# A change to a kernel

A Trainium2 kernel in Tile for eight cores. Each change is traced through the code before it is run; then its result is given, and at the end why.

## The inputs

From the reference program:

~~~python
D_MODEL = 1024
BATCH = 1
SEQ = 2048
DEPTH = 1
DEC_BATCH = 1
DEC_SEQ = 256
PAST_LEN = 128
HEAD_DIM = D_MODEL // 16
N_HEADS = 8
N_KV_HEADS = 2
GQA_GROUP = N_HEADS // N_KV_HEADS
WINDOW = 128
BLOCK = 128
N_FOURIER_GROUPS = 4
FOURIER_GROUP_WIDTH = D_MODEL // 16
N_MEM = 256
N_MEM_HEADS = 4
ATTN_WIDTH = N_HEADS * HEAD_DIM
KV_WIDTH = N_KV_HEADS * HEAD_DIM
FOURIER_WIDTH = N_FOURIER_GROUPS * FOURIER_GROUP_WIDTH
MEM_WIDTH = N_MEM_HEADS * HEAD_DIM
MIX_WIDTH = ATTN_WIDTH + FOURIER_WIDTH + MEM_WIDTH
IN_WIDTH = ATTN_WIDTH + 2 * KV_WIDTH + FOURIER_WIDTH + MEM_WIDTH
D_FF = 4 * D_MODEL
EPS = 1e-6
NEG_INF = -1e30
kernel_name = "hymba_style_window_gqa_fnet_memory_encoder"
_drawn_inputs = setup_float32
def setup_float32(seed: int = 0) -> dict:
    key = jax.random.key(0)
    ks = jax.random.split(key, 16)
    f32 = jnp.float32
    def gain(k, shape):
        return 1.0 + 0.02 * jax.random.normal(k, shape, f32)
    return {
        'x_prompt': jax.random.normal(ks[0], (BATCH, SEQ, D_MODEL), f32),
        'x_sample': jax.random.normal(ks[1], (DEC_BATCH, DEC_SEQ, D_MODEL), f32),
        'mem_prompt': jax.random.normal(ks[2], (BATCH, N_MEM, D_MODEL), f32),
        'mem_sample': jax.random.normal(ks[3], (DEC_BATCH, N_MEM, D_MODEL), f32),
        'g_mix': gain(ks[4], (DEPTH, D_MODEL)),
        'w_in': jax.random.normal(ks[5], (DEPTH, D_MODEL, IN_WIDTH), f32) * D_MODEL ** -0.5,
        'g_mem': gain(ks[6], (DEPTH, D_MODEL)),
        'w_mem_kv': jax.random.normal(ks[7], (DEPTH, D_MODEL, 2 * MEM_WIDTH), f32) * D_MODEL ** -0.5,
        'sinks': 0.5 * jax.random.normal(ks[8], (DEPTH, N_HEADS), f32),
        'g_grp': gain(ks[9], (DEPTH, MIX_WIDTH)),
        'w_out': jax.random.normal(ks[10], (DEPTH, MIX_WIDTH, D_MODEL), f32) * MIX_WIDTH ** -0.5,
        'g_ffn': gain(ks[11], (DEPTH, D_MODEL)),
        'w_ff1': jax.random.normal(ks[12], (DEPTH, D_MODEL, D_FF), f32) * D_MODEL ** -0.5,
        'w_ff2': jax.random.normal(ks[13], (DEPTH, D_FF, D_MODEL), f32) * D_FF ** -0.5,
        'g_final': gain(ks[14], (D_MODEL,)),
    }
def setup_float32(seed=0):
    import zlib
    import numpy as np
    out = dict(_drawn_inputs(seed))
    spreads = {}
    factors = {'g_mix': 2.911,
     'g_mem': 4.924,
     'sinks': 36.392,
     'g_grp': 3.672,
     'g_ffn': 3.72,
     'g_final': 8.228}
    for name, (base, spread) in spreads.items():
        noise = np.random.default_rng([zlib.crc32(name.encode()), seed]).standard_normal(out[name].shape)
        drawn = base * np.exp(spread * noise) if base else spread * noise
        out[name] = __import__('jax').numpy.asarray(drawn.astype(out[name].dtype))
    for name, factor in factors.items():
        out[name] = (out[name] * factor).astype(out[name].dtype)
    return out
def setup_inputs():
    return {k: jnp.asarray(v).astype(jnp.bfloat16) for k, v in setup_float32(0).items()}
~~~

## The kernel

This version passes the check below. Parts that the changes do not touch are left out, as marked.

~~~python
import numpy as np
import ml_dtypes
import concourse.bass as bass
from concourse import mybir
from concourse.masks import make_identity
BF = mybir.dt.bfloat16
F32 = mybir.dt.float32
AF = mybir.ActivationFunctionType
ALU = mybir.AluOpType
AX = mybir.AxisListType
NPBF = ml_dtypes.bfloat16
CORES = ("core_a", "core_b", "hbm")
EPS = 1e-6
NEG = -1e30
K = 1024
def input_shard_spec():
    return {
        "x_prompt": (None, CORES, None),
        "x_sample": (None, CORES, None),
        "mem_prompt": (None, CORES, None),
        "mem_sample": (None, CORES, None),
    }
def _tables():
    w = np.arange(64)
    n = np.arange(1024)
    dft = np.zeros((8, 128, 8, 2, 256), np.float32)
    for r in range(8):
        for par in range(2):
            k = 256 * r + 2 * np.arange(128) + par
            ang = 2 * np.pi * (np.outer(n, k) % 2048) / 2048.0
            cs = np.concatenate([np.cos(ang), np.sin(ang)], axis=1) / np.sqrt(2048.0)
            dft[r, :, :, par] = cs.reshape(8, 128, 256).transpose(1, 0, 2)
    dfts = np.zeros((8, 128, 2, 64), np.float32)
    ns = np.arange(256)
    for r in range(8):
        ang = 2 * np.pi * ((np.outer(ns, 32 * r + np.arange(32))) % 256) / 256.0
        cs = np.concatenate([np.cos(ang), np.sin(ang)], axis=1) / np.sqrt(256.0)
        dfts[r] = cs.reshape(2, 128, 64).transpose(1, 0, 2)
    angw = 2 * np.pi * (np.outer(w, w) % 64) / 64.0
    cw = np.zeros((128, 256), np.float32)
    for g in range(2):
        s = slice(64 * g, 64 * g + 64)
        cw[s, 64 * g:64 * g + 64] = np.cos(angw) / 8.0
        cw[s, 128 + 64 * g:128 + 64 * g + 64] = -np.sin(angw) / 8.0
    q = np.arange(128)[:, None]
    c = np.arange(128)[None, :]
    left = np.where(c >= q, -(q + 128.0 - c), NEG)
    cen = -np.abs(c - q).astype(np.float32)
    right = np.where(c <= q, -(128.0 + c - q), NEG)
    dist = np.zeros((8, 128, 5, 128), np.float32)
    for r in range(8):
        dist[r, :, 0] = left
        dist[r, :, 1] = left if r > 0 else NEG
        dist[r, :, 2] = cen
        dist[r, :, 3] = right
        dist[r, :, 4] = right if r < 7 else NEG
    bs = np.zeros((8, 128, 256), np.float32)
    for r in range(8):
        qi = 32 * r + np.arange(32)[:, None]
        ki = np.arange(256)[None, :]
        d = np.abs(ki - qi)
        bs[r] = np.tile(np.where(d <= 128, -d, NEG), (4, 1))
    stack = np.tile(np.eye(32, dtype=np.float32), (4, 1))
    misc = np.concatenate([cw, stack], axis=1)
    own = np.concatenate([dist.reshape(8, 128, 640), bs, dfts.reshape(8, 128, 128)], axis=2)
    f = lambda a: np.ascontiguousarray(a.astype(NPBF))
    return f(dft.reshape(8, 128, 4096)), f(own), f(misc)
class Lazy:
    def __init__(self, pool, tag, bufs, shape, dt, psum=False):
        self.pool, self.tag, self.bufs, self.shape, self.dt, self.psum = pool, tag, bufs, shape, dt, psum
        self.t = None
        self.uses = []
    def __call__(self):
        if self.t is None:
            self.t = self.pool.tile(list(self.shape), self.dt, name=self.tag, tag=self.tag, bufs=self.bufs)
        return self.t
class Sched:
    def __init__(self, t0):
        self.steps, self.writer, self.readers, self.t0 = [], {}, {}, t0
    def __call__(self, eng, fn, r=(), w=(), at=0.0, late=0):
        i = len(self.steps)
        deps = set()
        for k in r:
            if k in self.writer:
                deps.add(self.writer[k])
            if isinstance(k, Lazy) and k.psum:
                deps.update(self.readers.get(k, ()))
        for k in w:
            if k in self.writer:
                deps.add(self.writer[k])
            deps.update(self.readers.get(k, ()))
        for k in r:
            self.readers.setdefault(k, set()).add(i)
        for k in w:
            self.writer[k] = i
            self.readers[k] = set()
        tiles = {(k[0] if isinstance(k, tuple) else k) for k in (*r, *w)}
        tiles = [k for k in tiles if isinstance(k, Lazy)]
        for k in tiles:
            k.uses.append(i)
        self.steps.append((eng, fn, deps, tiles, at, i + late))
        return i
    def run(self):
        n = len(self.steps)
        end, start, who = [None] * n, [None] * n, [None] * n
        free = {}
        rings = {}
        todo = list(range(n))
        todo.sort(key=lambda i: self.steps[i][5])
        while todo:
            best = None
            for i in todo:
                eng, fn, deps, tiles, at, prio = self.steps[i]
                if any(end[d] is None for d in deps):
                    continue
                for e, dur in eng.items():
                    t = max(at, free.get(e, self.t0))
                    for d in deps:
                        t = max(t, end[d] + (0.0 if who[d] == e else 0.2))
                    ok = True
                    for k in tiles:
                        ring = rings.setdefault((k.pool, k.tag), [])
                        if k not in ring and len(ring) >= k.bufs:
                            old = ring[-k.bufs]
                            if any(end[u] is None for u in old.uses):
                                ok = False
                                break
                            t = max(t, max(end[u] for u in old.uses) + 0.2)
                    if not ok:
                        continue
                    key = (t, prio, t + dur)
                    if len(eng) > 1:
                        key = (t + 0.5 * dur - 0.5 * min(eng.values()), prio, t + dur)
                    if best is None or key < best[0]:
                        best = (key, i, e, t, dur)
            assert best is not None, "no step can go"
            _, i, e, t, dur = best
            start[i], end[i], who[i] = t, t + dur, e
            free[e] = t + dur
            for k in self.steps[i][3]:
                ring = rings[(k.pool, k.tag)]
                if k not in ring:
                    ring.append(k)
            todo.remove(i)
        self.end = max(end)
        for i in sorted(range(n), key=lambda i: (start[i], i)):
            self.steps[i][1](who[i])
def kernel(tc, ins, outs):
    nc = tc.nc
    t_dft, t_own, t_misc = _tables()
    d_dft = nc.inline_tensor(t_dft)
    d_own = nc.inline_tensor(t_own)
    d_misc = nc.inline_tensor(t_misc)
    pid = nc.partition_id()
    groups = [list(range(8))]
    x_p = ins["x_prompt"][0]
    x_s = ins["x_sample"][0]
    w_in = ins["w_in"][0].rearrange("(k p) n -> p k n", p=128)
    w_mem = ins["w_mem_kv"][0].rearrange("(k p) n -> p k n", p=128)
    w_out = ins["w_out"][0].rearrange("(k p) n -> p k n", p=128)
    w_ff1 = ins["w_ff1"][0].rearrange("(k p) n -> p k n", p=128)
    w_ff2 = ins["w_ff2"][0].rearrange("(k p) n -> p k n", p=128)
    from contextlib import ExitStack
    with ExitStack() as es:
        big = es.enter_context(tc.tile_pool(name="big", bufs=1))
        per = es.enter_context(tc.tile_pool(name="per", bufs=1))
        wk = es.enter_context(tc.tile_pool(name="wk", bufs=2))
        st = es.enter_context(tc.tile_pool(name="st", bufs=2))
        ps = es.enter_context(tc.tile_pool(name="ps", bufs=2, space=bass.MemoryType.PSUM))
        def bank(tag, name, shape=(128, 512), dt=F32):
            return ps.tile(list(shape), dt, name=name, tag=tag, bufs=2)
        es.enter_context(tc.manual_schedule())
        turn = [0]
        def any_bank(name, shape=(128, 512), dt=F32):
            turn[0] += 1
            return bank(("S", "T", "A", "F")[turn[0] % 4], name, shape, dt)
        def hold(load, after, why):
            tc.add_manual_dep(load.ins, after.ins.name,
                              mybir.DependencyInfo(mybir.DependencyClass.Sync, mybir.DependencyReason.DATA), reason=why)
        B = lambda kb: int(kb * 1024)
        wkvu = big.tile([128, 8, 512], BF, name="wkvu", offset=B(28))
        wqr = big.tile([128, 8, 512], BF, name="wqr", offset=B(36))
        wq = big.tile([128, 8, 512], BF, name="wq", offset=B(44))
        wqm = big.tile([128, 8, 256], BF, name="wqm", offset=B(52))
        wmm = big.tile([128, 8, 512], BF, name="wmm", offset=B(56))
        xm = big.tile([64, K], BF, name="xm", offset=B(64))
        identf = big.tile([128, 128], F32, name="identf", offset=B(66))
        onesf = big.tile([128, 128], F32, name="onesf", offset=B(66.5))
        diag = big.tile([128, 2, 128], F32, name="diag", offset=B(67))
        RB = big.tile([128, 352], F32, name="RB", offset=B(68))
        RBq = big.tile([128, 288], F32, name="RBq", offset=B(70))
        junk_s = big.tile([128, K], BF, name="junk_s", offset=B(72))
        junk_v = big.tile([128, K], BF, name="junk_v", offset=B(74))
        Ga = big.tile([128, 8, 512], BF, name="Ga", offset=B(80))
        Gb = big.tile([128, 8, 640], BF, name="Gb", offset=B(88))
        G2 = big.tile([128, 8, 256], BF, name="G2", offset=B(98))
        dft = big.tile([128, 8, 2, 256], BF, name="dft", offset=B(102))
        uE = big.tile([128, 2, 4, 512], BF, name="uE", offset=B(120))
        zero = big.tile([128, 512], BF, name="zero", offset=B(110))
        hT = big.tile([128, 8, 288], BF, name="hT", offset=B(144))
        Ma = big.tile([128, 512], BF, name="Ma", offset=B(148.5))
        Mb = big.tile([128, 640], BF, name="Mb", offset=B(149.5))
        M2 = big.tile([128, 256], BF, name="M2", offset=B(150.75))
        mT = big.tile([128, 8, 64], BF, name="mT", offset=B(151.25))
        xt = per.tile([128, 2, K], BF, name="xt")
        xs = per.tile([32, K], BF, name="xs")
        grm = per.tile([8, 128], BF, name="grm")
        grk = per.tile([8, 128], BF, name="grk")
        gro = per.tile([16, 128], BF, name="gro")
        misc = per.tile([128, 288], BF, name="misc")
        own = per.tile([128, 1024], BF, name="own")
# ... lines 212 to 214 left out
        sink = per.tile([128, 8], F32, name="sink")
        sinks_s = per.tile([128, 2], F32, name="sinks_s")
        eps_t = per.tile([128, 1], F32, name="eps_t")
        ssx = per.tile([128, 3], F32, name="ssx")
        gmix = per.tile([128, 8], F32, name="gmix")
        gmem = per.tile([128, 8], F32, name="gmem")
        gcol = per.tile([128, 16], F32, name="gcol")
        ident_t = per.tile([128, 128], BF, name="ident")
        ident = ident_t[:]
        rsx = per.tile([128, 3], F32, name="rsx")
        kx = per.tile([128, 512], BF, name="kx")
        vx = per.tile([128, 4, 128], BF, name="vx")
        nsink = per.tile([128, 8], F32, name="nsink")
        nsink_s = per.tile([128, 2], F32, name="nsink_s")
        qsc = per.tile([128, 4], F32, name="qsc")
        nslope = per.tile([128, 2], F32, name="nslope")
        nc.scalar.dma_start(out=xt[:, 0, :], in_=x_p[0:128, :])
        nc.scalar.preload_act_table_set("natural_log_exp_and_others")
        nc.scalar.dma_start(out=grk[:], in_=ins["g_mem"][0].rearrange("(k p) -> k p", p=128))
        nc.sync.dma_start(out=grm[:], in_=ins["g_mix"][0].rearrange("(k p) -> k p", p=128))
        nc.sync.dma_start(out=xt[:, 1, :], in_=x_p[128:256, :])
        nc.sync.dma_start(out=wkvu[:, 0:4], in_=w_in[:, 0:4, 512:1024])
        nc.sync.dma_start(out=xs[:], in_=x_s[:, :])
        nc.sync.dma_start(out=wkvu[:, 4:8], in_=w_in[:, 4:8, 512:1024])
        nc.sync.dma_start(out=xm[0:32, :], in_=ins["mem_prompt"][0])
        nc.sync.dma_start(out=xm[32:64, :], in_=ins["mem_sample"][0])
        nc.sync.dma_start(out=wmm[:], in_=w_mem)
        nc.sync.dma_start(out=wqr[:], in_=w_in[:, :, 0:512])
        make_identity(nc, ident)
        ccm = tc.collective(replica_groups=groups, shared_outs=[Ga[:], Gb[:], G2[:]], sems=3)
        cc = ccm.__enter__()
        nc.gpsimd.dma_start(out=own[:, 0:640], in_=d_own[bass.ds(pid, 1), :, 0:640].rearrange("o p f -> p (o f)"))
        make_identity(nc, identf[:])
        nc.gpsimd.memset(onesf[:], 1.0)
# ... lines 249 to 261 left out
        def warm(n, cols=512):
            wu = any_bank("wu")
            for _ in range(n):
                nc.tensor.matmul(wu[:, 0:cols], lhsT=zero[:, 0:128], rhs=zero[:, 0:cols], start=True, stop=True)
        warm(6)
        def rstd(dst, ssq, width, power=-0.5):
            rows, n = ssq.shape
            ln = st.tile([128, n], F32, name="ln", tag=f"ln{n}", bufs=4)
            nc.scalar.activation(ln[0:rows], ssq, AF.Ln, bias=eps_t[0:rows], scale=1.0 / width)
            nc.scalar.activation(dst, ln[0:rows], AF.Exp, scale=power)
        nc.scalar.activation(junk_s[:], xt[:, 0], AF.Square, accum_out=ssx[:, 0:1])
        gp = any_bank("gp", (128, 8), BF)
        nc.tensor.transpose(gp[:], grm[:], ident[0:8, 0:8])
        nc.vector.tensor_copy(gmix[:], gp[:])
        for b in range(2):
            for k0, k1 in ((0, 5), (5, 8)):
                tp = any_bank("tp", (128, k1 - k0, 128), BF)
                for k in range(k0, k1):
                    nc.tensor.transpose(tp[:, k - k0], xt[:, b, 128 * k:128 * k + 128], ident)
                dst = hT[:, :, 128 * b:128 * b + 128]
                if k0 == 0:
                    nc.vector.tensor_tensor(dst[:, 0:k1], tp[:], gmix[:, 0:k1].unsqueeze(2).broadcast_to([128, k1, 128]),
                                            ALU.mult)
                else:
                    for k in range(k0, k1):
                        nc.scalar.activation(dst[:, k], tp[:, k - k0], AF.Copy, scale=gmix[:, k:k + 1])
        tp = any_bank("tp", (128, 8, 32), BF)
        for k in range(8):
# ... lines 290 to 294 left out
        ssm = per.tile([64, 1], F32, name="ssm")
        rsm = per.tile([64, 1], F32, name="rsm")
# ... lines 297 to 301 left out
        for kh in range(2):
# ... lines 303 to 306 left out
            if kh == 1:
                for i in range(3):
                    rows = 32 if i == 2 else 128
                    dg = st.tile([32, 32], F32, name="diag_s", bufs=1)[:] if i == 2 else diag[:, i]
                    nc.vector.tensor_scalar_mul(dg, identf[0:rows, 0:rows], rsx[0:rows, i:i + 1])
# ... lines 312 to 329 left out
        qT = big.tile([128, 4, 288], BF, name="qT", offset=B(136))
        qmT = big.tile([128, 2, 288], BF, name="qmT", offset=B(138.5))
        qTs = big.tile([128, 4, 32], BF, name="qTs", offset=B(143.75))
        kvm = big.tile([128, 4, 2, 256], BF, name="kvm", offset=B(128))
        ksm = big.tile([128, 4, 256], BF, name="ksm", offset=B(132))
        vm = big.tile([128, 2, 2, 256], BF, name="vm", offset=B(134))
        smv = big.tile([128, 2, 384], BF, name="smv", offset=B(140))
        PQ = big.tile([128, 2, 2, 256], BF, name="PQ", offset=B(141.5))
        PQs = big.tile([128, 2, 64], BF, name="PQs", offset=B(143.5))
        hA = per.tile([128, 8, 128], BF, name="hA")
        hB = per.tile([128, 8, 160], BF, name="hB")
        hx = [hA[:], hB[:, :, 0:128], hB[:, :, 128:160]]
        x1 = [xt[:, 0], xt[:, 1], xs[:]]
        junk = wk.tile([128, K], BF, name="junk", bufs=1)
        rf = [per.tile([128, 1], F32, name=f"rf{t}") for t in range(3)]
        negms = [st.tile([128, 8], F32, name=f"negm{b}", bufs=1) for b in range(2)]
        lsums = [st.tile([128, 8], F32, name=f"lsum{b}", bufs=1) for b in range(2)]
        h1 = {}
        wf1, wf2, wod = [], [], {}
        i0 = cc.remote_dma_broadcast_einops(Ga[:], Ma[:], remote_sem=cc.sems[0], repeat="R p f -> S p R f")
        ib = cc.remote_dma_broadcast_einops(Gb[:], Mb[:], remote_sem=cc.sems[2], repeat="R p f -> S p R f")
        rstd(rsm[:], ssm[:], K)
        gp = any_bank("gp2", (128, 8), BF)
# ... lines 353 to 357 left out
        dgm = st.tile([64, 64], F32, name="diag_m", bufs=1)
# ... lines 359 to 368 left out
        nc.vector.tensor_tensor(M2[:].rearrange("p (t m) -> p t m", t=4), pm[:],
                                RB[:, 288:352].unsqueeze(1).broadcast_to([128, 4, 64]), ALU.mult)
        i1 = cc.remote_dma_broadcast_einops(G2[:], M2[:], remote_sem=cc.sems[1], repeat="R p f -> S p R f")
        d = nc.sync.dma_start(out=wqm[:], in_=w_in[:, :, 1024:1280])
        g = nc.gpsimd.tensor_copy(kx[:, 128:384], Ma[:, 256:512])
        nc.gpsimd.tensor_copy(vx[:, 1:3], Ma[:, 0:256].rearrange("p (b f) -> p b f", b=2))
        hold(d, g, "the broadcasts go first")
        nc.sync.dma_start(out=dft[:], in_=d_dft[bass.ds(pid, 1), :, :].rearrange("o p f -> p (o f)"))
        nc.sync.dma_start(out=own[:, 640:1024], in_=d_own[bass.ds(pid, 1), :, 640:1024].rearrange("o p f -> p (o f)"))
        for gi in range(4):
            nc.gpsimd.tensor_copy(sinks_s[32 * gi:32 * gi + 32, :], sink[32 * gi:32 * gi + 32, gi:gi + 5:4])
# ... lines 380 to 386 left out
        def q_proj(j):
            p = any_bank("pq", (128, 288))
            for k in range(8):
                nc.tensor.matmul(p[:], lhsT=wq[:, k, 128 * j:128 * j + 128], rhs=hT[:, k, :], start=(k == 0), stop=(k == 7))
            nc.vector.scalar_tensor_tensor(qT[:, j], p[:], qsc[:, j:j + 1], RBq[:], ALU.mult, ALU.mult)
# ... lines 392 to 395 left out
        q_proj(0)
        lslot = (pid + 7) % 8
        rslot = (pid + 1) % 8
        T_X = 26.2
        S = Sched(25.0)
        pe = lambda cols, n=1: {"PE": cols / 1900.0 + 0.002 * n}
        PSUM_TAGS = dict(S=2, T=2, A=2, F=2)
        def psum(tag, shape=(128, 512), dt=F32):
            return Lazy(ps, tag, PSUM_TAGS[tag], shape, dt, psum=True)
        def work(tag, bufs, shape, dt):
            return Lazy(wk, tag, bufs, shape, dt)
        def copier(dst, src):
            return lambda e: (nc.scalar.copy(dst(), src()) if e == "ACT" else nc.vector.tensor_copy(dst(), src()))
        def fl(dve, act):
            return {"DVE": dve, "ACT": act}
        S({"Pool": 0.1}, lambda e: cc.wait_inc(cc.sems[0], i0, acquire=[Ga[:]]), w=["Ga"], at=T_X)
        S({"Pool": 0.46}, lambda e: (
            nc.gpsimd.tensor_copy(kx[:, 0:128], Ga[:, bass.ds(lslot, 1), 384:512].rearrange("p o f -> p (o f)")),
            nc.gpsimd.tensor_copy(kx[:, 384:512], Ga[:, bass.ds(rslot, 1), 256:384].rearrange("p o f -> p (o f)"))),
          r=["Ga"], w=["kx"])
        S({"Pool": 0.46}, lambda e: (
            nc.gpsimd.tensor_copy(vx[:, 0, :], Ga[:, bass.ds(lslot, 1), 128:256].rearrange("p o f -> p (o f)")),
            nc.gpsimd.tensor_copy(vx[:, 3, :], Ga[:, bass.ds(rslot, 1), 0:128].rearrange("p o f -> p (o f)"))),
          r=["Ga"], w=["vx"])
        S({"Pool": 0.1}, lambda e: cc.wait_inc(cc.sems[2], ib, acquire=[Gb[:]]), w=["G"], at=T_X + 3.6)
        def rec_attn(b, hp):
            negm, l = negms[b], lsums[b]
            Ps = []
            for kv in range(2):
# ... lines 425 to 428 left out
                P = work("P", 4, (128, 384), BF)
                Ps.append(P)
                def f_s(e, Sp=Sp, rs=rs):
                    nc.tensor.matmul(Sp()[:], lhsT=qT[rs, hp, 128 * b:128 * b + 128],
                                     rhs=kx[rs, 128 * b:128 * b + 384], start=True, stop=True)
                def f_m(e, Sp=Sp, sc=sc, h=h):
                    bb = dist[:, 1:4, :] if b == 0 else dist[:, 0:5:2, :]
                    nc.vector.tensor_tensor_reduce(
                        sc()[:].rearrange("p (c k) -> p c k", c=3), Sp()[:].rearrange("p (c k) -> p c k", c=3), bb,
                        -(2.0 ** -(h + 1)), nsink[:, h:h + 1], ALU.add, ALU.min, negm[:, h:h + 1])
                def f_e(e, sc=sc, P=P, h=h):
                    nc.scalar.activation(P()[:], sc()[:], AF.Exp, bias=negm[:, h:h + 1], scale=-1.0,
                                         accum_out=l[:, h:h + 1])
# ... lines 442 to 447 left out
                def f_t(e, kv=kv):
                    for c in range(3):
                        nc.tensor.transpose(pt()[:, kv, c], Ps[kv]()[:, 128 * c:128 * c + 128], ident)
                S(pe(384, 3), f_t, r=[Ps[kv]], w=[(pt, kv)])
            S(fl(0.47, 0.69), copier(lambda: pT()[:], lambda: pt()[:]), r=[(pt, 0), (pt, 1)], w=[pT])
            def f_v(e):
                for kv in range(2):
                    h = 4 * kv + hp
                    for c in range(3):
                        nc.tensor.matmul(pos[b]()[:, h], lhsT=pT()[:, kv, c], rhs=vx[:, b + c, 64 * kv:64 * kv + 64],
                                         start=(c == 0), stop=(c == 2))
# ... lines 459 to 473 left out
        def rec_norm(t, key, src, o, wd):
            rows = 32 if t == 2 else 128
            ssq = Lazy(st, "ssy", 6, (128, 1), F32)
            ln = Lazy(st, "lny", 6, (128, 1), F32)
            r = Lazy(st, "rsy", 6, (128, 1), F32)
            def f(e):
                nc.scalar.activation(junk[0:rows, 0:wd], src(), AF.Square, accum_out=ssq()[0:rows])
                nc.scalar.activation(ln()[0:rows], ssq()[0:rows], AF.Ln, bias=eps_t[0:rows], scale=1.0 / wd)
                nc.scalar.activation(r()[0:rows], ln()[0:rows], AF.Exp, scale=-0.5)
            S({"ACT": 0.55 + wd / 1200.0}, f, r=[key], w=[ssq, ln, r])
            engs = {"DVE": 0.13 + wd / 1920.0}
            if not key.psum:
                engs["Pool"] = 0.15 + wd / 700.0
            S(engs, lambda e: (nc.gpsimd if e == "Pool" else nc.vector).tensor_scalar_mul(
                ybs[t]()[0:rows, o:o + wd], src(), r()[0:rows]), r=[key, r], w=[(ybs[t], o)])
        def rec_transposed(t, keys, src, gofs, tag, rounds):
            rows = 32 if t == 2 else 128
            for k0 in range(0, 8, 4):
                tp = psum(tag, (128, 4, rows), BF)
                def f_t(e, tp=tp, k0=k0):
                    for k in range(k0, k0 + 4):
                        nc.tensor.transpose(tp()[:, k - k0], src()[0:rows, 128 * k:128 * k + 128], ident[0:rows, 0:rows])
                def f_c(e, tp=tp, k0=k0):
                    if e == "DVE":
                        nc.vector.tensor_tensor(hx[t][:, k0:k0 + 4], tp()[:],
                                                gcol[:, gofs + k0:gofs + k0 + 4].unsqueeze(2)
                                                .broadcast_to([128, 4, rows]), ALU.mult)
                    else:
                        for k in range(k0, k0 + 4):
                            nc.scalar.activation(hx[t][:, k], tp()[:, k - k0], AF.Copy,
                                                 scale=gcol[:, gofs + k:gofs + k + 1])
                S(pe(4 * rows, 4), f_t, r=list(keys(k0)), w=[tp])
                S(fl(0.07 + 4 * rows / 960.0, 4 * (0.145 + rows / 1200.0)), f_c, r=[tp], w=[("hx", t, k0, rounds)])
        def rec_out(t):
            rec_transposed(t, lambda k0: [(ybs[t], 0)] if k0 == 0 else [(ybs[t], 512), (ybs[t], 768)], lambda: ybs[t]()[:],
                           0, "FTT"[t], 0)
            hk = [("hx", t, 0, 0), ("hx", t, 4, 0)]
            if t < 2:
                for n in range(2):
# ... lines 513 to 515 left out
                        def f(e, p=p, s=s, kq=kq):
                            for k in range(kq, kq + 2):
                                nc.tensor.matmul(p()[:], lhsT=hx[t][:, k], rhs=wod["wo"][:, k, s], start=(k == 0),
                                                 stop=(k == 7))
                        S(pe(1024, 2), f, r=hk + ["wo"], w=[(p, kq)])
                    S({"DVE": 0.61}, lambda e, p=p, s=s: nc.vector.tensor_add(x1[t][:, s], p()[:], x1[t][:, s]),
                      r=[(p, kq) for kq in range(0, 8, 2)], w=[("x1", t, n)])
            else:
                part = work("tokrow", 3, (128, K), BF)
                for n in range(2):
                    p = psum("S")
                    s = slice(512 * n, 512 * n + 512)
                    def f(e, p=p, s=s):
                        for k in range(8):
                            j = k % 4
                            nc.tensor.matmul(p()[32 * j:32 * j + 32, :], lhsT=hx[2][:, k], rhs=wod["wo"][:, k, s],
                                             start=(k < 4), stop=(k >= 4), tile_position=(0, 32 * j))
# ... lines 533 to 541 left out
        def rec_ffn_in(t):
            rec_transposed(t, lambda k0: [("x1", t, k0 // 4)] + [("hx", t, a, 0) for a in (0, 4)], lambda: x1[t], 8,
                           "FTT"[t], 1)
        def rec_mem(t):
            rows = 32 if t == 2 else 128
            cs = slice(128 * t, 128 * t + rows)
            s = 1 if t == 2 else 0
            negm = Lazy(st, "negmm", 3, (128, 4), F32)
            l = Lazy(st, "lsumm", 3, (128, 4), F32)
            P = work("Pm", 2, (128, 4, 256), BF)
# ... lines 552 to 556 left out
                def f_s(e, Sp=Sp, rs=rs):
                    for j in range(2):
                        nc.tensor.matmul(Sp()[:, j], lhsT=qmT[rs, j, cs], rhs=kvm[rs, j, s], start=True, stop=True)
                def f_m(e, Sp=Sp, r=r):
                    nc.vector.tensor_reduce(negm()[0:rows, 2 * r:2 * r + 2], Sp()[:], AX.X, ALU.max, negate=True)
                def f_e(e, Sp=Sp, r=r):
                    for j in range(2):
                        i = 2 * r + j
                        nc.scalar.activation(P()[0:rows, i], Sp()[:, j], AF.Exp, bias=negm()[0:rows, i:i + 1],
                                             accum_out=l()[0:rows, i:i + 1])
# ... lines 567 to 570 left out
                def f_t(e, r=r):
                    for i in (2 * r, 2 * r + 1):
                        for c in range(2):
                            nc.tensor.transpose(pt()[:, i, c], P()[0:rows, i, 128 * c:128 * c + 128],
                                                ident[0:rows, 0:rows])
# ... lines 576 to 580 left out
            def f_v(e):
                for i in range(4):
                    hd = 2 * (i % 2) + i // 2
                    for c in range(2):
                        nc.tensor.matmul(po()[:, hd], lhsT=pT()[:, i, c, 0:rows], rhs=vm[:, s, c, 64 * hd:64 * hd + 64],
                                         start=(c == 0), stop=(c == 1))
            S(pe(512, 8), f_v, r=[pT, ("vm", s)], w=[po])
            S({"DVE": 0.1}, lambda e: nc.vector.reciprocal(l()[0:rows], l()[0:rows]), r=[(l, 0), (l, 1)], w=[(l, 2)])
            def f_y(e):
                for par in range(2):
                    nc.vector.tensor_tensor(ym()[0:rows, par:4:2], po()[:, par:4:2],
                                            l()[0:rows, 2 * par:2 * par + 2].unsqueeze(2).broadcast_to([rows, 2, 64]),
                                            ALU.mult)
            S({"DVE": 0.42}, f_y, r=[po, (l, 2)], w=[ym])
            rec_norm(t, ym, lambda: ym()[0:rows].rearrange("p h d -> p (h d)"), 768, 256)
        def rec_mem_values(s):
            tp = psum("T", (128, 2, 2, 128), BF)
            def f(e):
                for t in range(2):
                    for c in range(2):
                        nc.tensor.transpose(tp()[:, c, t], kvm[:, 2 + t, s, 128 * c:128 * c + 128], ident)
            S(pe(512, 4), f, r=[("kvm", s)], w=[tp])
            S(fl(0.34, 0.48), copier(lambda: vm[:, s].rearrange("p c (t f) -> p c t f", t=2), lambda: tp()[:]),
              r=[tp], w=[("vm", s)])
# ... lines 605 to 608 left out
                    def f(e, par=par, half=half):
                        for R in (2 * half, 2 * half + 1):
                            for b in range(2):
                                nc.tensor.matmul(p()[:, par], lhsT=uE[:, par, R, 256 * b + 128 * c:256 * b + 128 * c + 128],
                                                 rhs=dft[:, 2 * R + b, par], start=(R + b == 0), stop=(R == 3 and b == 1))
# ... lines 614 to 617 left out
        def rec_width(t):
            rows = 32 if t == 2 else 128
            p = psum("A" if t == 2 else "F", (rows, 256))
            def f(e):
                for c in range(2):
                    if t == 2:
                        lc, ls = PQs[:, c, 0:32], PQs[:, c, 32:64]
                    else:
                        lc, ls = PQ[:, c, 0, 128 * t:128 * t + 128], PQ[:, c, 1, 128 * t:128 * t + 128]
                    nc.tensor.matmul(p()[:, 128 * c:128 * c + 128], lhsT=lc, rhs=misc[:, 0:128], start=True, stop=False)
                    nc.tensor.matmul(p()[:, 128 * c:128 * c + 128], lhsT=ls, rhs=misc[:, 128:256], start=False, stop=True)
            S(pe(512, 4), f, r=["PQs"] if t == 2 else [("PQ", 0), ("PQ", 1)], w=[p])
            rec_norm(t, p, lambda: p()[:], 512, 256)
        def rec_sample_values():
            tp = psum("T", (128, 2, 3, 128), BF)
            def f(e):
                for i in range(3):
                    for c in range(2):
                        nc.tensor.transpose(tp()[:, c, i], ksm[:, 1 + i, 128 * c:128 * c + 128], ident)
# ... lines 637 to 640 left out
            def f(e):
                for c in range(2):
                    for n in range(2):
                        nc.tensor.matmul(p()[:, c], lhsT=smv[:, n, 128 + 128 * c:256 + 128 * c], rhs=dfts[:, n],
                                         start=(n == 0), stop=(n == 1))
            S(pe(256, 4), f, r=["smv", "own2"], w=[p])
            S(fl(0.2, 0.2), copier(lambda: PQs[:], lambda: p()[:]), r=[p], w=["PQs"])
        def rec_attn_sample():
# ... lines 649 to 651 left out
            es = Lazy(st, "es2", 1, (128, 2), F32)
            Ps = []
            for kv in range(2):
                rs = slice(64 * kv, 64 * kv + 64)
                Sp = psum("S", (128, 256))
                sc = work("sc", 3, (128, 384), F32)
                P = work("P", 4, (128, 384), BF)
                Ps.append(P)
                S(pe(256), lambda e, Sp=Sp, rs=rs: nc.tensor.matmul(
                    Sp()[:], lhsT=qTs[rs].rearrange("p j n -> p (j n)"), rhs=ksm[rs, 0, :], start=True, stop=True),
                  r=["ksm", "qTs"], w=[Sp])
                S({"DVE": 0.46}, lambda e, Sp=Sp, sc=sc, kv=kv: nc.vector.tensor_tensor_reduce(
                    sc()[:, 0:256], Sp()[:], bsm, nslope[:, kv:kv + 1], nsink_s[:, kv:kv + 1], ALU.add, ALU.min,
                    negm()[:, kv:kv + 1]), r=[Sp, "own2"], w=[sc, (negm, kv)])
                S({"ACT": 0.5}, lambda e, sc=sc, P=P, kv=kv: nc.scalar.activation(
                    P()[:, 0:256], sc()[:, 0:256], AF.Exp, bias=negm()[:, kv:kv + 1], scale=-1.0,
                    accum_out=l()[:, kv:kv + 1]), r=[sc, (negm, kv)], w=[P, (l, kv)])
            S({"DVE": 0.1}, lambda e: nc.vector.tensor_add(es()[:], negm()[:], sinks_s[:]),
              r=[(negm, 0), (negm, 1)], w=[es])
            S({"ACT": 0.1}, lambda e: nc.scalar.activation(es()[:], es()[:], AF.Exp), w=[es])
            S({"DVE": 0.35}, lambda e: (nc.vector.tensor_add(l()[:], l()[:], es()[:]),
                                        nc.vector.reciprocal(l()[:], l()[:])), r=[es, (l, 0), (l, 1)], w=[(l, 2)])
            pt = psum("T", (128, 2, 2, 128), BF)
            pT = work("pTs", 1, (128, 2, 2, 128), BF)
            for kv in range(2):
                S({"DVE": 0.2}, lambda e, kv=kv: nc.vector.tensor_scalar_mul(Ps[kv]()[:, 0:256], Ps[kv]()[:, 0:256],
                                                                            l()[:, kv:kv + 1]), r=[(l, 2)], w=[Ps[kv]])
                def f_t(e, kv=kv):
                    for c in range(2):
                        nc.tensor.transpose(pt()[:, kv, c], Ps[kv]()[:, 128 * c:128 * c + 128], ident)
                S(pe(256, 2), f_t, r=[Ps[kv]], w=[(pt, kv)])
            S(fl(0.34, 0.48), copier(lambda: pT()[:], lambda: pt()[:]), r=[(pt, 0), (pt, 1)], w=[pT])
            def f_v(e):
                for kv in range(2):
                    for g in range(4):
                        for c in range(2):
                            nc.tensor.matmul(po()[:, 4 * kv + g], lhsT=pT()[:, kv, c, 32 * g:32 * g + 32],
                                             rhs=smv[:, c, 64 * kv:64 * kv + 64], start=(c == 0), stop=(c == 1))
            S(pe(1024, 16), f_v, r=[pT, "smv"], w=[po])
            rec_norm(2, po, lambda: po()[:].rearrange("p h d -> p (h d)"), 0, 512)
        def rec_ff1(hin, hkeys, f0, m, dst, n):
            p = psum("F", (128, m, n))
            r = work("rl", 2, (128, 512), F32)
            rv = lambda: r()[:, 0:m * n].rearrange("p (m n) -> p m n", m=m)
            for i in range(m):
                ff = f0 + i
                def f(e, i=i, ff=ff):
                    for k in range(8):
                        nc.tensor.matmul(p()[:, i], lhsT=wf1[ff // 4][:, k, 128 * (ff % 4):128 * (ff % 4) + 128],
                                         rhs=hin[:, k], start=(k == 0), stop=(k == 7))
                S(pe(8 * n, 8), f, r=hkeys + [("wf1", ff // 4)], w=[(p, i)])
            S({"ACT": 0.06 + m * n / 1200.0}, lambda e: nc.scalar.activation(rv(), p()[:], AF.Relu),
              r=[(p, i) for i in range(m)], w=[r])
            S({"DVE": 0.07 + m * n / 960.0}, lambda e: nc.vector.tensor_tensor(h1[dst][:, f0:f0 + m, :], rv(), rv(),
                                                                              ALU.mult), r=[r], w=[(dst, f0)])
        pos = [psum("A", (128, 8, 64)) for _ in range(2)]
        def arrive(key, at, fn=None):
            S({key if isinstance(key, str) else "c%d" % key[1]: 0.0}, (lambda e: fn()) if fn else (lambda e: None), w=[key], at=at)
        arrive("wqm", 32.9)
        arrive("dft", 36.1)
        arrive("own2", 36.5)
        def rec_q(j):
            p = psum("F", (128, 288))
            def f(e):
                for k in range(8):
                    nc.tensor.matmul(p()[:], lhsT=wq[:, k, 128 * j:128 * j + 128], rhs=hT[:, k, :],
                                     start=(k == 0), stop=(k == 7))
            S(pe(2304, 8), f, w=[p])
            S({"DVE": 0.44}, lambda e: nc.vector.scalar_tensor_tensor(qT[:, j], p()[:], qsc[:, j:j + 1], RBq[:],
                                                                      ALU.mult, ALU.mult), r=[p], w=[("qT", j)])
        def rec_qm(j):
            p = psum("F", (128, 288))
            def f(e):
                for k in range(8):
                    nc.tensor.matmul(p()[:], lhsT=wqm[:, k, 128 * j:128 * j + 128], rhs=hT[:, k, :],
                                     start=(k == 0), stop=(k == 7))
            S(pe(2304, 8), f, r=["wqm"], w=[p])
            S({"DVE": 0.37}, lambda e: nc.vector.tensor_tensor(qmT[:, j], p()[:], RBq[:], ALU.mult), r=[p], w=["qmT%d" % j])
        S({"Pool": 0.1}, lambda e: (cc.wait_inc(cc.sems[1], i1, acquire=[G2[:]]), ccm.__exit__(None, None, None)),
          r=["G"], w=["G2"], at=T_X + 5.1)
        def load_ff1(c):
            wf1.append(big.tile([128, 8, 512], BF, name=f"wf1_{c}", offset=B(8 * c)))
            nc.sync.dma_start(out=wf1[c][:], in_=w_ff1[:, :, 512 * c:512 * c + 512])
        def loads(e):
            wod["wo"] = big.tile([128, 8, K], BF, name="wo", offset=B(64))
            nc.sync.dma_start(out=wod["wo"][:], in_=w_out)
            for c in range(2, 8):
                load_ff1(c)
        G2v = G2[:].rearrange("p r (t s m) -> p t s r m", t=4, s=2)
        Gu = Gb[:, :, 0:512].rearrange("p r (b f) -> p r b f", b=2)
        uEv = uE[:].rearrange("p a r (b f) -> p a r b f", b=2)
        def rec_u(par, b):
            S({"Pool": 2.0}, lambda e: nc.gpsimd.tensor_tensor(uEv[:, par, :, b], Gu[:, 0:4, b], Gu[:, 4:8, b],
                                                              ALU.subtract if par else ALU.add),
              r=["G"], w=[("uE", par)])
        S({"SP": 4.0}, lambda e: (load_ff1(0), load_ff1(1)), w=[("wf1", 0), ("wf1", 1)], at=36.5)
        def rec_loads():
            S({"SP": 7.0}, loads, r=["qmT0", "qmT1", "own2", ("wf1", 0)], w=["wo"], at=41.0)
            for c in range(2, 8):
                S({"SP": 3.2}, lambda e: None, r=["wo"], w=[("wf1", c)])
        def rec_kvm(s_):
            S({"ACT": 0.95, "Pool": 1.4}, lambda e: (nc.scalar.copy if e == "ACT" else nc.gpsimd.tensor_copy)(
                kvm[:, :, s_].rearrange("p t (r m) -> p t r m", r=8), G2v[:, :, s_]), r=["G2"], w=[("kvm", s_)])
        def rec_ksm():
            S({"Pool": 1.34}, lambda e: [nc.gpsimd.tensor_copy(ksm[:, i].rearrange("p (r m) -> p r m", r=8),
                                                              Gb[:, :, 512 + 32 * i:544 + 32 * i]) for i in range(4)],
              r=["G"], w=["ksm"])
            S({"ACT": 0.2}, lambda e: nc.scalar.copy(qTs[:], qT[:, :, 256:288]), r=[("qT", j) for j in range(4)],
              w=["qTs"])
        rec_q(1)
        rec_attn(0, 0)
        rec_q(2)
        rec_attn(0, 1)
        rec_q(3)
        rec_attn(0, 2)
        rec_attn(0, 3)
        rec_kvm(0)
        rec_close(0)
        rec_qm(0)
        rec_qm(1)
        rec_loads()
        for par in range(2):
            for b in range(2):
                rec_u(par, b)
        rec_attn(1, 0)
        rec_mem_values(0)
        rec_mem(0)
        rec_attn(1, 1)
        rec_fourier(0)
        rec_fourier(1)
        rec_width(0)
        rec_width(1)
        rec_attn(1, 2)
        rec_attn(1, 3)
        rec_out(0)
        rec_ffn_in(0)
        rec_close(1)
        rec_mem(1)
        rec_ksm()
        rec_kvm(1)
        rec_out(1)
        rec_ffn_in(1)
        rec_sample_values()
        rec_mem_values(1)
        rec_attn_sample()
        rec_mem(2)
        rec_width(2)
        rec_out(2)
        rec_ffn_in(2)
        def mk_h1a(e):
            h1["A"] = big.tile([128, 32, 128], BF, name="h1a", offset=B(144))
        S({"x": 0.0}, mk_h1a, r=["qmT0", "qmT1", "kx", "vx"], w=["h1a"])
        hkA = [("hx", 0, 0, 1), ("hx", 0, 4, 1), "h1a"]
        hkB = [("hx", t, a, 1) for t in (1, 2) for a in (0, 4)] + ["h1b"]
        def mk_h1b(e):
            h1["B"] = big.tile([128, 32, 160], BF, name="h1b", offset=B(64))
        S({"x": 0.0}, mk_h1b, r=[("x1", t, n) for t in range(3) for n in range(2)], w=["h1b"])
        fb = 0
        for c in range(8):
            rec_ff1(hA, hkA, 4 * c, 4, "A", 128)
        while fb < 32:
            m = min(3, 32 - fb)
            rec_ff1(hB, hkB, fb, m, "B", 160)
            fb += m
        S.run()
        print("estimate", S.end)
        h1a, h1b = h1["A"], h1["B"]
        h1v = [h1a, h1b[:, :, 0:128], h1b[:, :, 128:160]]
        for c in range(8):
            wf2.append(big.tile([128, 4, K], BF, name=f"wf2_{c}", offset=B(136 - 8 * c)))
            nc.sync.dma_start(out=wf2[c][:], in_=w_ff2[:, 4 * c:4 * c + 4, :])
        gfin = big.tile([128, K], BF, name="gfin", offset=B(54))
        nc.sync.dma_start(out=gfin[:], in_=ins["g_final"].rearrange("(o n) -> o n", o=1).broadcast_to([128, K]))
        def ffn_rstd(t):
            rows = 32 if t == 2 else 128
            ssq = st.tile([128, 1], F32, name="ssf", bufs=2)
            nc.scalar.activation(junk[0:rows], x1[t], AF.Square, accum_out=ssq[0:rows])
            rstd(rf[t][0:rows], ssq[0:rows], K, -1.0)
        def col_tiled(lf, rf, nk):
            part = wk.tile([128, K], BF, name="tokrow", tag="tokrow", bufs=3)
            q = []
            for n in range(2):
                p = bank("S", "pct")
                for kk in range(0, nk, 4):
                    for j in range(4):
                        nc.tensor.matmul(p[32 * j:32 * j + 32, :], lhsT=lf(kk + j),
                                         rhs=rf(kk + j, n), start=(kk == 0), stop=(kk == nk - 4),
                                         tile_position=(0, 32 * j))
                s = slice(512 * n, 512 * n + 512)
                if n:
                    nc.scalar.copy(part[:, s], p[:])
                else:
                    nc.vector.tensor_copy(part[:, s], p[:])
            for n in range(2):
                s = slice(512 * n, 512 * n + 512)
                u = bank("T", "pst", (32, 512))
                nc.tensor.matmul(u[:], lhsT=misc[:, 256:288], rhs=part[:, s], start=True, stop=True)
                q.append(u[:])
            return q
        def token_rows(tag, lf, rf, nk, done):
            for n in range(2):
                p = bank(tag, "ptk")
                for k in range(nk):
                    nc.tensor.matmul(p[:], lhsT=lf(k), rhs=rf(k, n), start=(k == 0), stop=(k == nk - 1))
                done(n, p[:])
        def final(t):
            rows = 32 if t == 2 else 128
            sq = st.tile([128, 2], F32, name="sq", bufs=2)
            x2 = big.tile([128, K], F32, name=f"x2_{t}", offset=B(56))
            def half(n, q):
                s = slice(512 * n, 512 * n + 512)
                nc.vector.scalar_tensor_tensor(x2[0:rows, s], q, rf[t][0:rows], x1[t][:, s], ALU.mult, ALU.add)
                nc.scalar.activation(junk[0:rows, s], x2[0:rows, s], AF.Square, accum_out=sq[0:rows, n:n + 1])
                nc.vector.tensor_tensor(x2[0:rows, s], x2[0:rows, s], gfin[0:rows, s], ALU.mult)
            def close():
                ss = st.tile([128, 1], F32, name="ssfin", bufs=2)
                r = st.tile([128, 1], F32, name="rfin", bufs=2)
                nc.vector.tensor_add(ss[0:rows], sq[0:rows, 0:1], sq[0:rows, 1:2])
                rstd(r[0:rows], ss[0:rows], K)
                ob = big.tile([128, K], BF, name=f"ob{t}", offset=B(48 + 2 * t))
                nc.vector.tensor_scalar_mul(ob[0:rows, 0:640], x2[0:rows, 0:640], r[0:rows])
                nc.scalar.activation(ob[0:rows, 640:K], x2[0:rows, 640:K], AF.Copy, scale=r[0:rows])
                rv = big.tile([rows, 8, K], BF, name=f"recv{t}", offset=B(16 * t))
                with tc.collective(replica_groups=groups, shared_outs=[rv[:]], sems=1) as cc:
                    inc = cc.remote_dma_broadcast_einops(rv[:], ob[0:rows], remote_sem=cc.sems[0],
                                                         repeat="R p f -> S p R f")
                    cc.wait_inc(cc.sems[0], inc, acquire=[rv[:]])
                if t < 2:
                    dst = outs[0][0].rearrange("(r b p) f -> b p r f", b=2, p=128)[t]
                else:
                    dst = outs[1][0].rearrange("(r p) f -> p r f", p=32)
                nc.sync.dma_start(out=dst, in_=rv[:])
            return half, close
        def ff2(t):
            lf = lambda k: h1v[t][:, k, :]
            rw = lambda k, n: wf2[k // 4][:, k % 4, 512 * n:512 * n + 512]
            half, close = final(t)
            if t == 2:
                for n, q in enumerate(col_tiled(lf, rw, 32)):
                    half(n, q)
            else:
                token_rows("FA"[t], lf, rw, 32, half)
            close()
        for t in range(3):
            ffn_rstd(t)
        for t in range(3):
            ff2(t)
~~~

## The check

Each version is built for the chip and then run in the instruction-level simulator with its race detector on. The run must end, and the outputs must be finite and agree with the reference within bounds. A version can fail by a data race, a semaphore race, a deadlock, NaN or inf, wrong values, a read of memory that it has not written, or a refusal by the build. The simulator fills memory that was never written with NaN and refuses most reads of bytes that still belong to an earlier tile. Tile gives a tile its slot at its first write; tiles of one tag take their slots in the order in which the code first writes them, while other ready work may be reordered; a deadlock over slots is found when the kernel is built.

## Change 1, to the kernel above

~~~diff
--- before.py
+++ after.py
@@ -2,6 +2,7 @@
 import ml_dtypes
 import concourse.bass as bass
 from concourse import mybir
+from concourse.replica_groups import PhysicalAddress, get_dma_mask_from_physical, logical_to_physical_core_id
 from concourse.masks import make_identity
 BF = mybir.dt.bfloat16
 F32 = mybir.dt.float32
@@ -814,7 +815,6 @@
             rec_ff1(hB, hkB, fb, m, "B", 160)
             fb += m
         S.run()
-        print("estimate", S.end)
         h1a, h1b = h1["A"], h1["B"]
         h1v = [h1a, h1b[:, :, 0:128], h1b[:, :, 128:160]]
         for c in range(8):
@@ -871,16 +871,28 @@
                 ob = big.tile([128, K], BF, name=f"ob{t}", offset=B(48 + 2 * t))
                 nc.vector.tensor_scalar_mul(ob[0:rows, 0:640], x2[0:rows, 0:640], r[0:rows])
                 nc.scalar.activation(ob[0:rows, 640:K], x2[0:rows, 640:K], AF.Copy, scale=r[0:rows])
-                rv = big.tile([rows, 8, K], BF, name=f"recv{t}", offset=B(16 * t))
-                with tc.collective(replica_groups=groups, shared_outs=[rv[:]], sems=1) as cc:
-                    inc = cc.remote_dma_broadcast_einops(rv[:], ob[0:rows], remote_sem=cc.sems[0],
-                                                         repeat="R p f -> S p R f")
-                    cc.wait_inc(cc.sems[0], inc, acquire=[rv[:]])
+                rv, sem = recv[t], oc.sems[t]
+                for arm in tc.SwitchCoreId([mybir.EngineType.Pool]):
+                    r = arm.logical % 8
+                    if r:
+                        to = logical_to_physical_core_id(arm.logical - r, arm.node_id_4)
+                        dst = PhysicalAddress.from_phys(to, node_id=arm.node_id_4)
+                        oc.remote_dma(rv[:, r], ob[0:rows], remote_sem=sem, pid=dst.pnc, routing_id=dst.rid,
+                                      dma_engine_mask=get_dma_mask_from_physical(arm.pa.phys, to))
+                    else:
+                        if t == 0:
+                            oc.wait_entry_barrier(synchronizes=[])
+                        n = 0
+                        for q in range(1, 8):
+                            other = logical_to_physical_core_id(arm.logical + q, arm.node_id_4)
+                            n += get_dma_mask_from_physical(other, arm.pa.phys).bit_count()
+                        oc.wait_inc(sem, n, acquire=[rv[:]])
                 if t < 2:
                     dst = outs[0][0].rearrange("(r b p) f -> b p r f", b=2, p=128)[t]
                 else:
                     dst = outs[1][0].rearrange("(r p) f -> p r f", p=32)
-                nc.sync.dma_start(out=dst, in_=rv[:])
+                nc.sync.dma_start(out=dst[:, 0], in_=ob[0:rows])
+                nc.sync.dma_start(out=dst[:, 1:8], in_=rv[:, 1:8])
             return half, close
         def ff2(t):
             lf = lambda k: h1v[t][:, k, :]
@@ -894,5 +906,7 @@
             close()
         for t in range(3):
             ffn_rstd(t)
-        for t in range(3):
-            ff2(t)
+        recv = [big.tile([128 if t < 2 else 32, 8, K], BF, name=f"recv{t}", offset=B(16 * t)) for t in range(3)]
+        with tc.collective(replica_groups=groups, shared_outs=[x[:] for x in recv], sems=3) as oc:
+            for t in range(3):
+                ff2(t)
~~~

### Trace

1. The diff, hunk by hunk.
 - The import adds `PhysicalAddress`, `get_dma_mask_from_physical` and `logical_to_physical_core_id`.
 - `print("estimate", S.end)` goes.
 - In `close()`, the per-tile collective with its broadcast and wait goes. A `tc.SwitchCoreId` on Pool replaces it: cores with `r != 0` issue one `oc.remote_dma` into `rv[:, r]`, and cores with `r == 0` wait on `oc.sems[t]` for `n`.
 - The output store splits in two: slot 0 from `ob[0:rows]`, slots 1 to 7 from `rv[:, 1:8]`.
 - At the end, three `recv` tiles at 0, 16 and 32 KiB are made before the loop, and one collective with `sems=3` surrounds the three `ff2` calls.

2. Removing the print removes no instruction. `S.run()` still emits every step.

3. Does the new `r = arm.logical % 8` damage the tile `r`? In `close()`, `r = st.tile([128, 1], F32, name="rfin", bufs=2)` is used by `rstd(r[0:rows], ...)`, `tensor_scalar_mul` and `activation(... scale=r[0:rows])`. All three stand above the switch, and each call makes its own local. `dst` is likewise a `PhysicalAddress` inside an arm, then reassigned to the output view before the stores. The name `n` is local to `close()`; `half` takes its own `n` as a parameter. All three rebindings are harmless.

4. Space, by address. `recv0` covers 0 to 16 KiB, `recv1` 16 to 32, and `recv2` 32 to 48. `ob0`, `ob1` and `ob2` start at 48, 50 and 52; `gfin` occupies 54 to 56; `x2_t` occupies 56 to 60. `h1b` starts at 64 and takes 32 × 160 × 2 = 10 KiB, ending at 74. `wf2[7]` starts at 80 and `wf2[0]` ends at 144, where `h1a` begins and runs to 152. The receive tiles therefore cover none of the tiles that `ff2` still reads.

5. Who used 0 to 48 KiB before? The `wf1_c` tiles at `B(8 * c)`, for c = 0 to 5, were the last holders, read by the `rec_ff1` matmuls. Those are emitted by `S.run()`, ahead of the collective. Could a sender overwrite `wf1` on the root while the root is still in FF1? The tiles are `shared_outs`, so the collective's entry concerns exactly their availability. For t = 0 the root calls `oc.wait_entry_barrier(synchronizes=[])`, since it issues no remote DMA of its own. Senders meet the barrier through `oc.remote_dma`, as far as the collective interface provides it. The printed code shows no bypass of that interface.

6. The three transfers by hand. For t = 0, core 1 has `r = 1`, destination logical 0, and slot `rv[:, 1]` of shape [128, 1024], fed by `ob[0:128]` of the same shape. Core 4 writes slot 4 and core 7 writes slot 7. For t = 1 the destination is `recv1`. For t = 2 the source is `ob[0:32]` and the slot is [32, 1024]. Each root slot 1 to 7 has one writer per t, and slot 0 is neither written nor read. The slots are disjoint, so two senders never meet on a byte.

7. Is the wait count sound? A sender's mask is `get_dma_mask_from_physical(arm.pa.phys, to)`, with itself as source and the root as destination. The root sums `get_dma_mask_from_physical(other, arm.pa.phys).bit_count()` for q = 1 to 7, using the same ordered pairs. If each engine named in the mask contributes one increment, the sum is exactly the full count. The Trainium skill's page on DMA says a semaphore counts participating engines and that only the full count means all data landed; it does not give the rule for a masked remote DMA. The t = 2 source has 32 rows and t = 0 has 128, both multiples of 16. The formula agrees with itself on both ends; the increment convention remains an assumption.

8. Could increments of different t satisfy the wrong wait? Each t uses its own `oc.sems[t]`, waited once, with contributions only from that t's seven transfers. A fast core that has reached t = 1 while core 7 is still at t = 0 raises `sems[1]`, not `sems[0]`. This avoids the hazard the DMA page describes for transfers sharing one semaphore.

9. Deadlock? Senders never wait for data from the root; the root waits only for senders. All cores run the same t order. The Pool queue at the root may stand at t = 0's wait while later compute goes on, because `ff2(1)` uses PE, DVE, ACT and SP. No cycle appears.

10. Source lifetime. `ob0`, `ob1` and `ob2` have distinct offsets and are written once each, by DVE for columns 0 to 639 and ACT for 640 to 1023. Nothing overwrites them afterwards, so a slow remote read stays valid. The local store of `ob` is another read, which does not conflict.

11. Stores. At the root, `dst[:, 0]` takes the root's own rows; `dst[:, 1:8]` takes [rows, 7, 1024] from `rv[:, 1:8]`, acquired after the full count. For t < 2, `dst` has shape [128, 8, 1024]; for t = 2 it is [32, 8, 1024]. The two stores write disjoint DRAM, and row order matches the old `R` slot order.

12. What do cores 1 to 7 store? Their `rv` receives nothing, since every transfer targets the root. They copy old SBUF bytes to slots 1 to 7, and their own rows to slot 0. These local outputs are not the full result. Two questions follow: whether the check compares them, and whether the read is refused as bytes of `wf1`. The tile is listed in `shared_outs` and its `acquire` is recorded in the traced root arm, so Tile sees a writer; on the other cores no data write occurs. The old bytes are finite weights, not unwritten memory. The printed code does not say which core's output is compared. This stays open; G or F would follow if these copies are examined.

13. Weighing. Space, slots, semaphores and source lifetimes close. The left-out parts of the record functions are untouched by the diff. The riskiest new access is the read of `rv[:, 1:8]`: at the root it is closed by `oc.wait_inc(sem, n, acquire=[rv[:]])`; on other cores it yields discarded bytes only if the root's output is the result. The design gathers to one core on purpose, and no certain failure was found on the root's path. The forecast is a pass, with G the main alternative.

Verdict before the run: it passes the check (chance of passing: 62 in 100).

### Result

The version read memory that it had not written, or went out of bounds.

~~~text
concourse.bass_interp.WorkerFailure: Worker process crashed during simulation: 3 (exit code 1), 4 (exit code 1), 5 (exit code 1), 6 (exit code 1), 7 (exit code 1), 8 (exit code 1)
Worker 3 raised RuntimeError: Attempt to read data for sbuf tensor recv0_1848 (id: 220) accessed memory that's potentially conflicting with
- wf1_0_624 (line 734, id: 97)
- wf1_1_626 (line 734, id: 98)
~~~

## Trying a fix

Step 12 raised this read and left it open: worker 3's store reads slots 1 to 7 of `recv0`, 0 to 16 KiB, where `wf1_0` and `wf1_1` lay. Only the `r == 0` core receives data, so both stores belong in its arm, for every `t`.

~~~diff
--- before.py
+++ after.py
@@ -888,10 +888,10 @@
                             n += get_dma_mask_from_physical(other, arm.pa.phys).bit_count()
                         oc.wait_inc(sem, n, acquire=[rv[:]])
-                if t < 2:
-                    dst = outs[0][0].rearrange("(r b p) f -> b p r f", b=2, p=128)[t]
-                else:
-                    dst = outs[1][0].rearrange("(r p) f -> p r f", p=32)
-                nc.sync.dma_start(out=dst[:, 0], in_=ob[0:rows])
-                nc.sync.dma_start(out=dst[:, 1:8], in_=rv[:, 1:8])
+                        if t < 2:
+                            dst = outs[0][0].rearrange("(r b p) f -> b p r f", b=2, p=128)[t]
+                        else:
+                            dst = outs[1][0].rearrange("(r p) f -> p r f", p=32)
+                        nc.gpsimd.dma_start(out=dst[:, 0], in_=ob[0:rows])
+                        nc.gpsimd.dma_start(out=dst[:, 1:8], in_=rv[:, 1:8])
             return half, close
         def ff2(t):
~~~

Cores with `r != 0` no longer read any `recv` tile, and in the root arm the store waits for that arm's count. The stores move to `nc.gpsimd` because the switch covers only Pool. Space and counts stay. The main risk is that the check also compares the outputs of the other seven cores, which now stay unwritten; a smaller one is a count `n` that the first fault hid. A pass is somewhat likelier than not. Chance of passing: 57 in 100.

The patched version passed the check.

The run confirms that no refused read remains and that count `n` and the unwritten outputs of the other seven cores pass; the patched version was not run on a chip. It cures the fault in `close()` for all three `t`. "Both stores belong in its arm" is too wide: the slot 0 store reads only `ob`, valid on each core. The patch gives up that store elsewhere and, at the root, moves it from SP's queue, which the switch does not cover, into the Pool switch.

## Why change 1 failed

The rule comes from the stated check: most reads of bytes that still belong to an earlier tile are refused, this store's among them, whatever becomes of the value. Before the change, each core received all eight slots of `rv` by the broadcast, and its store waited for `cc.wait_inc(cc.sems[0], inc, acquire=[rv[:]])`.

On a chip the other cores would have stored stale FF1 weights into their own `dst[:, 1:8]` (not run); whether anyone compares those outputs is not printed, so harm is unclear.

The trace in hindsight. Step 12 reached the place and let it go. It named `wf1`, then added "Tile sees a writer" and "The old bytes are finite weights, not unwritten memory". Finite or not, the bytes were another tile's, and a declaration in another core's arm writes no byte here. Step 13 then let the read pass as "discarded bytes" on the condition that the root's output is the result; the check refuses the read itself, before any output is compared.

Step 9 is also off: `oc.wait_inc` by default holds no engine, so Pool does not stand at t = 0's wait; the later read of `rv` waits for the count. In step 7 the count stays an assumption for the failing run, but the patched version keeps those lines and passes.

Step 5's offsets, `wf1_c` at `B(8 * c)`, already gave the message's pair.

To carry over. When a broadcast to all cores becomes a gather to one, check on every core which lines after the switch still read the receive buffer, and whether anything, a sender or that core itself, writes those bytes there first; a wait declared in one core's arm gives the others no data.
